# A change to a kernel

A Trainium2 kernel in raw Bass. Each change is traced through the code before it is run; then its result is given, and at the end why.

## The inputs

From the reference program:

~~~python
D_MODEL = 2048
BATCH = 1
SEQ = 256
DEPTH = 1
MLA_HEADS = 8
MLA_Q_RANK = 512
MLA_KV_RANK = 256
MLA_NOPE_DIM = 128
MLA_ROPE_DIM = 64
MLA_QK_DIM = MLA_NOPE_DIM + MLA_ROPE_DIM
MLA_V_DIM = 128
MLA_WIDTH = MLA_HEADS * MLA_V_DIM
ROPE_THETA = 10000.0
Q_BLOCK = 128
NEG_INF = -1e30
GLA_HEADS = 4
GLA_VALUE_DIM = D_MODEL // 2
GLA_KEY_DIM = GLA_VALUE_DIM // 2
GLA_HEAD_K = GLA_KEY_DIM // GLA_HEADS
GLA_HEAD_V = GLA_VALUE_DIM // GLA_HEADS
GLA_GATE_RANK = 16
GLA_GATE_TAU = 16.0
GLA_CHUNK = 64
MIX_WIDTH = MLA_WIDTH + GLA_VALUE_DIM
IN_SPLITS = (MLA_Q_RANK, MLA_KV_RANK, MLA_ROPE_DIM,
             GLA_KEY_DIM, GLA_KEY_DIM, GLA_VALUE_DIM, GLA_GATE_RANK, GLA_VALUE_DIM)
IN_COLS = sum(IN_SPLITS)
D_FF = -(-8 * D_MODEL // (3 * 256)) * 256
N_MOD = 6
RMS_EPS = 1e-6
N_MEM = 256
NSA_HEADS = 16
NSA_GROUPS = 4
NSA_HPG = NSA_HEADS // NSA_GROUPS
HEAD_DIM = 64
NSA_WIDTH = NSA_HEADS * HEAD_DIM
KV_WIDTH = NSA_GROUPS * HEAD_DIM
CMP_LEN = 32
CMP_STRIDE = 16
def setup_inputs(seed=0):
    out = dict(first_inputs(seed))
    for name, value in second_inputs(seed + 1).items():
        if name != "x":
            out[name + "_2"] = value
    return out
def setup_inputs(seed=0):
    import zlib
    import numpy as np
    out = dict(_drawn_inputs(seed))
    spreads = {}
    factors = {'g_pre_mix': 2.747,
     'g_post_mix': 4.431,
     'g_q': 8.0,
     'g_kv': 7.691,
     'g_gla': 15.135,
     'g_pre_ffn': 4.171,
     'g_post_ffn': 18.768,
     'rel_bias_2': 2.868,
     'ln_mix_pre_2': 4.563,
     'ln_mix_post_2': 4.875,
     'ln_x_pre_2': 5.249,
     'ln_x_post_2': 14.878,
     'ln_mem_2': 3.442,
     'ln_ffn_pre_2': 3.566,
     'ln_ffn_post_2': 17.056,
     'cmp_pe_2': 24.174,
     'pool_scale_2': 5.413}
    for name, (base, spread) in spreads.items():
        noise = np.random.default_rng([zlib.crc32(name.encode()), seed]).standard_normal(out[name].shape)
        drawn = base * np.exp(spread * noise) if base else spread * noise
        out[name] = __import__('jax').numpy.asarray(drawn.astype(out[name].dtype))
    for name, factor in factors.items():
        out[name] = (out[name] * factor).astype(out[name].dtype)
    return out
~~~

## The kernel

This version passes the check below. Parts that the changes do not touch are left out, as marked.

~~~python
from contextlib import ExitStack, contextmanager
import numpy as np
import concourse.bass as bass
from concourse import mybir
F32 = mybir.dt.float32
F32R = mybir.dt.float32r
I32 = mybir.dt.int32
U32 = mybir.dt.uint32
ACT = mybir.ActivationFunctionType
ALU = mybir.AluOpType
AX = mybir.AxisListType
P = 128
SEQ, D, RB = 256, 2048, 2
KT = D // P
EPS = 1e-6
NEG = -1e30
MH, QR, KVR, NOPE, ROPE, VD = 8, 512, 256, 128, 64, 128
# ... lines 18 to 29 left out
ZCH = [(Z_VG + 640, 400), (Z_QG, GKEY), (Z_KG, GKEY), (Z_VG, 320), (Z_VG + 320, 320), (0, 416), (416, 416), (Z_RG, 512), (Z_RG + 512, 512)]
ZN = len(ZCH)
NH, NG, HD = 16, 4, 64
# ... lines 33 to 35 left out
NCMP = (SEQ - CL) // CS + 1
# ... lines 37 to 45 left out
Z2_PARTS = [(0, Z2_M // Z2N), (Z2_M, 2 * D // Z2N)]
# ... lines 47 to 52 left out
POOL_BANK = (2, 3, 6, 7)
# ... lines 54 to 56 left out
XH, XD = 4, 128
DFF = 5632
FN = DFF // 512
# ... lines 60 to 99 left out
class Slabs:
# ... lines 101 to 105 left out
    def loop(self, i, count, praw, plin, i0=0):
        assert praw % 4 == 0 and plin % 2 == 0
        r, n = self.raw, self.lin
        self.i, self.i0, self.praw, self.plin = i, i0, praw, plin
        yield
        assert self.raw == r + praw and self.lin == n + plin, (self.raw - r, self.lin - n)
        self.i = None
        self.praw = self.plin = 0
        self.raw += praw * (count - 1)
        self.lin += plin * (count - 1)
# ... lines 116 to 119 left out
    def lins(self, ahead=0):
        return self.plus(self.lin + ahead, self.plin)
# ... lines 122 to 132 left out
        self.eng.wait_ge(self.sem, self.n)
TURNS = [("mem", 8, 2), ("x", 8, 1), ("cq", 2, 2), ("ckv", 1, 2), ("o", 8, 0), ("f1", 8, 1), ("z2", 8, 2),
         ("att", 4, 0), ("y", 8, 0), ("xq", 8, 2), ("xo", 2, 0), ("f2", 8, 2)]
TURN_N = {name: n for name, n, _ in TURNS}
# ... lines 137 to 143 stand in the diff
POST = ["o", "y1", "mix", "xo", "y2"]
CHUNKS = [("xkv", 2), ("zin", ZN), ("uq", 3), ("uv", 2), ("wout", 4), ("zin2", 2 * Z2N), ("mix", 4), ("xq", 1), ("xo", 4)]
CHUNK0 = {name: sum(n for _, n in CHUNKS[:k]) for k, (name, _) in enumerate(CHUNKS)}
def turn_bank(name, b):
    if name in LOW:
        return 2 + (TURN0[name] + b) % 2
    return 4 + (b % 4 if name in WIDE else (TURN0[name] + b) % 2)
def added(name, chunk=3, blocks=RB):
    return 4 * RB * POST.index(name) + RB * chunk + blocks
def build(nc, A, out):
    ctx = ExitStack()
    with ctx:
        named = {}
        def S(name):
            if name not in named:
                named[name] = ctx.enter_context(nc.semaphore(name))
            return named[name]
        base = [-(-nc.sbuf_base // 64) * 64]
        def sb(name, shape, dt=F32):
            t = nc.alloc_sbuf_tensor_at(name, shape, dt, offset=base[0])
            base[0] += -(-4 * int(np.prod(shape[1:])) // 32) * 32
            return t
# ... lines 166 to 170 left out
        X = sb("X", [P, RB, D])
        xt0 = base[0]
        XTh = sb("XTh", [P, KT, SEQ], F32R)
        xt1 = base[0]
        XTl = sb("XTl", [P, KT, SEQ], F32R)
# ... lines 176 to 182 left out
        CON = sb("CON", [P, CONST_W])
        vT = sb("vT", [P, P])
        bT = sb("bT", [P, P])
        modA = sb("modA", [P, 4, KT])
        gT = sb("gT", [P, KT])
        cT = sb("cT", [P, KT])
        nstat = sb("nstat", [P, len(NORMS), 3, RB])
        psq = sb("psq", [P, len(POST), RB, 4])
# ... lines 191 to 196 stand in the diff
        posi = sb("posi", [P, RB], I32)
        posf = sb("posf", [P, RB])
        assert base[0] <= nc.sbuf_usable_end, (base[0], nc.sbuf_usable_end)
        Z = at("Z", [P, RB, ZW], zb)
        Z2 = at("Z2", [P, RB, Z2W], zb)
        ROWB = at("ROWB", [P, RB, D], zb)
        MEM = at("MEM", [P, RB, D], xt0)
        XS = at("XS", [P, KT, SEQ], zb + 4 * 4096)
        HROW = at("HROW", [P, RB, 512], zb + 4 * 4096)
        SIL = at("SIL", [P, RB, 512], zb + 4 * 5120)
        JUNK = at("JUNK", [P, D], zb + 4 * 8192)
# ... lines 208 to 210 left out
        ACC = at("ACC", [P, D], zb + 4 * 13408)
# ... lines 212 to 215 left out
        G = at("G", [P, D], misc)
# ... lines 217 to 221 left out
        PB = [ctx.enter_context(nc.psum_tensor(f"bank{b}", [P, 512], F32)) for b in range(8)]
# ... lines 223 to 230 left out
        V_PRE_MIX, V_PRE_FFN, V_LN_MIX, V_LN_X, V_LN_MEM, V_LN_FFN, V_C, V_GQ, V_GKV, V_PS = (
# ... lines 232 to 306 left out
        slab_done, hi_made, slab_used, chunk_out = S("slab_done"), S("hi_made"), S("slab_used"), S("chunk_out")
        landed = [S(f"slab_landed{k}") for k in range(4)]
        @block.sync
        def _(sp):
# ... lines 311 to 452 left out
            sp.wait_ge(S("x_added"), added("mix"))
# ... lines 454 to 457 left out
            sp.wait_ge(S("x_added"), added("xo"))
            load("gain_in", G[:, :], A["ln_ffn_post_2"].partition_broadcast(P))
            rows = out.rearrange("(r p) n -> p r n", p=P)
            for c in range(4):
                sp.wait_ge(S("x_added"), added("y2", c))
# ... lines 463 to 465 left out
        def _(act):
            st = Slabs()
            def f(out_, in_, func, name, **kw):
                act.activation(out_, in_, func, **kw).then_inc(S(name), 1)
            def hi(width=2048):
                act.wait_ge(landed[st.raw % 4], st.landed())
                if st.lin >= 2:
                    act.wait_ge(slab_used, st.lins(-1))
                act.activation(wh[:, st.lin % 2, 0:width], raw[:, st.raw % 4, 0:width], ACT.Copy).then_inc(hi_made, 1)
                st.next()
# ... lines 476 to 481 stand in the diff
                    if ready is not None:
                        act.wait_ge(S("x_added"), added(ready, blocks=r + 1))
                    act.wait_ge(S("squared"), RB * j + r) if j + r else None
                    f(JUNK[:, junk:junk + n], src(r), ACT.Square, "squared", accum_out=nstat[:, j, 0, r:r + 1])
                act.wait_ge(S("squared"), RB * j + RB)
                f(nstat[:, j, 1, :], nstat[:, j, 0, :], ACT.Sqrt, "rooted", scale=1.0 / n, bias=eps[:, 0:1])
            def post_square(name, c, ready=None):
                m = 4 * RB * POST.index(name) + RB * c
                for r in range(RB):
                    ready(r)
                    if m + r >= 4:
                        act.wait_ge(S("part_sq"), m + r - 3)
                    f(JUNK[:, 512 * ((m + r) % 4):512 * ((m + r) % 4) + 512], ROWB[:, r, 512 * c:512 * c + 512], ACT.Square,
                      "part_sq", accum_out=psq[:, POST.index(name), r, c:c + 1])
            def post_root(name):
                j = NORMS.index(name)
                act.wait_ge(S("squared"), RB * j + RB)
                f(nstat[:, j, 1, :], nstat[:, j, 0, :], ACT.Sqrt, "rooted", scale=1.0 / D, bias=eps[:, 0:1])
            def norm_rows(name, src, dst, blocks=1):
                j = NORMS.index(name)
                act.wait_ge(S("rooted_inv"), j + 1)
                for r in range(blocks):
                    f(dst(r), src(r), ACT.Copy, "normed", scale=nstat[:, j, 2, r:r + 1])
            def turn_hi(name, dst, k0=0, gain=None, between=None):
                for b in range(TURN_N[name]):
                    g = TURN0[name] + b
                    if between and b in (4, 6):
                        between()
                    if gain is not None:
                        act.wait_ge(S("turned"), g + 1)
                        for k in range(2):
                            kt = 2 * b + k
                            f(dst[:, k0 + kt, :], PB[turn_bank(name, b)][:, SEQ * k:SEQ * k + SEQ], ACT.Copy, "turn_hi",
                              scale=gain[:, kt:kt + 1])
                        continue
                    if name in GAINED:
                        act.wait_ge(S("gained"), GAIN0[name] + b + 1)
                        src = TMP[:, g % 2, :] if name != "x" else XS[:, 2 * b:2 * b + 2, :].rearrange("p t n -> p (t n)")
                    else:
                        act.wait_ge(S("turned"), g + 1)
                        src = PB[turn_bank(name, b)][:, :]
                    f(dst[:, k0 + 2 * b:k0 + 2 * b + 2, :].rearrange("p t n -> p (t n)"), src, ACT.Copy, "turn_hi")
                if between:
                    between()
            def chunk_evac(c, dst, width, scale=1.0, done=None, it=None):
                act.wait_ge(slab_used, done)
                for r in range(RB):
                    act.activation(dst(r), PB[2 * (c % 2) + r][:, 0:width], ACT.Copy, scale=scale(r) if callable(scale) else scale)\
                        .then_inc(chunk_out, 1)
# ... lines 531 to 668 left out
            for b in range(4):
# ... lines 670 to 672 left out
                act.wait_ge(S("kT_made"), b + 1) if b < 3 else act.wait_ge(slab_used, st.lins(-1))
                f(kTn[b // 2][:, 2 * (b % 2):2 * (b % 2) + 2, :].rearrange("p h n -> p (h n)"),
                  PB[(4, 5, 6, 7)[b]][:, :], ACT.Copy, "kT_out")
            for c in range(2):
                act.wait_ge(S("v_made"), c + 1) if c == 0 else act.wait_ge(slab_used, st.lins())
                for r in range(RB):
                    act.activation(vrow[:, r, 512 * c:512 * c + 512], PB[2 * ((CHUNK0["uv"] + c) % 2) + r][:, :],
                                   ACT.Copy).then_inc(chunk_out, 1)
            act.wait_ge(S("kr_turned"), 1)
            f(krT[:, :], PB[4][0:ROPE, 0:SEQ], ACT.Copy, "kr_out")
            for h in range(MH + 2):
# ... lines 684 to 690 left out
                if 0 <= g < MH:
                    act.wait_ge(S("maxed"), RB * (g + 1))
                    for r in range(RB):
                        part = prob[:, g % 2, P * r:P * (2 * r + 1)]
                        f(part, part, ACT.Exp, "exped", bias=mst[:, g % 4, 0, r:r + 1], accum_out=mst[:, g % 4, 1, r:r + 1])
                g = h - 2
                if 0 <= g < MH:
# ... lines 698 to 700 left out
                    f(probT[:, g % 2, :], PB[2 + g % 2][:, 0:3 * P], ACT.Copy, "pT_out")
            skip(7)
            hi()
            def ada_hi():
                skip()
                hi()
# ... lines 707 to 712 stand in the diff
                    if c or s == 3:
                        ada_hi()
                    if c and s == 0:
                        chunk_squared("o", "wout", c - 1, st.lin - 2)
                    if (c, s) == (1, 1):
# ... lines 718 to 731 stand in the diff
                    act.wait_ge(S("rooted_inv"), NORMS.index(pre) + 1)
                b0 = RB * FN * k
                def chunk(j):
                    for _ in range(0 if isinstance(j, int) else 3):
                        hi()
                    skip(st.praw == 16)
                    hi()
                    hi()
                    act.wait_ge(slab_used, st.lins(-2))
                    if not isinstance(j, int) or k or j:
                        act.wait_ge(S("h_made"), j * RB + b0)
                    for r in range(RB):
                        act.activation(SIL[:, r, :], PB[r][:, :], ACT.Silu,
                                       scale=nstat[:, NORMS.index(pre), 2, r:r + 1] if k else 1.0).then_inc(S("silu_out"), 1)
                    for _ in range(2):
                        hi()
                def hidden_hi(j):
                    for b in range(2):
                        act.wait_ge(S("h_turned"), j * 2 + (b0 + b + 1))
                        act.activation(HTh[:, 2 * b:2 * b + 2, :].rearrange("p t n -> p (t n)"), PB[4 + b][:, :],
                                       ACT.Copy).then_inc(S("hid_hi"), 1)
# ... lines 753 to 755 left out
                for first, last, per in ((0, FN_ADA, 16), (FN_ADA, FN - 1, 12)) if k == 0 else ((0, FN - 1, 12),):
                    with act.Fori(first, last) as i, st.loop(i, last - first, per, 12, first):
                        chunk(i + 1)
                        for n in range(5):
                            if n in (0, 2, 4):
                                skip(per == 16)
                            hi()
                        hidden_hi(i + 1)
                    if per == 16:
                        for b in range(4):
# ... lines 766 to 791 stand in the diff
                c0, width = Z2_PARTS[part]
                for r in range(RB):
                    act.wait_ge(S("first_row"), n - 3) if r == 0 else act.wait_ge(slab_used, first + 4 * (n - 3))
                    act.activation(Z2[:, r, c0 + width * k:c0 + width * k + width], PB[r][:, 0:width], ACT.Copy,
                                   scale=z2_scale(r)).then_inc(chunk_out, 1)
# ... lines 797 to 801 left out
            def probs(u):
                nk = P * (unit(u)[3] + 1)
                act.wait_ge(S("n_maxed"), u + 1)
                for b in range(2):
                    f(NSPROB(u % 4)[:, b * nk:b * nk + nk], NSPROB(u % 4)[:, b * nk:b * nk + nk], ACT.Exp, "n_exped",
                      bias=nst[:, u % 8, 0, b:b + 1], accum_out=nst[:, u % 8, 1, b + 1:b + 2])
# ... lines 808 to 813 left out
            def merge_gate(c0, n):
                act.wait_ge(chunk_out, RB * (CHUNK0["zin2"] + Z2N + (c0 + n) // 512))
                for r in range(RB):
                    part = Z2[:, r, Z2_M + c0:Z2_M + c0 + n]
                    f(part, part, ACT.Sigmoid, "merge_gated")
            for m in range(STEPS):
# ... lines 820 to 831 left out
                if m == STEP_Q[-1]:
                    act.wait_ge(S("nq_turned"), 4)
                    for k in range(4):
                        for a in range(2):
                            par = k % 2
                            dst = Z2[HD * par:HD * par + HD, k // 2, 0:NH * HD].rearrange("p (m a c) -> p a m c", m=2, a=2)[:, a, :, :]
                            f(dst, PB[4 + k][HD * a:HD * a + HD, :].rearrange("p (m c) -> p m c", m=2), ACT.Copy, "nq_out",
                              scale=HD ** -0.5)
# ... lines 840 to 847 left out
                if m == STEP_CS[-1]:
                    for r in range(RB):
                        act.wait_ge(S("c_shifted"), r + 1)
                        part = pcs[:, r, :, 0:(NCMP0, NCMP)[r]]
# ... lines 852 to 862 left out
            act.wait_ge(slab_used, first + STEPS)
# ... lines 864 to 870 left out
            for s in range(16):
                hi()
                if s == 2:
                    merge_gate(3072, 1024)
            turn_hi("y", XTh, between=hi)
            for c in range(4):
                for s in range(4):
                    if c or s == 3:
# ... lines 879 to 886 stand in the diff
            hi()
            chunk_evac(CHUNK0["xq"], lambda r: HROW[:, r, :], 512, scale=lambda r: nstat[:, NORMS.index("xq"), 2, r:r + 1],
                       done=st.lin - 1)
            for b in range(2):
                act.wait_ge(S("xq_turned"), b + 1)
                f(xqT[:, 2 * b:2 * b + 2, :].rearrange("p h n -> p (h n)"), PB[6 + b][:, :], ACT.Copy, "xq_out",
                  scale=XD ** -0.5)
            for h in range(XH + 1):
                if h < XH:
                    act.wait_ge(S("x_maxed"), h + 1)
                    for r in range(RB):
                        if h >= 2:
                            act.wait_ge(S("xp_turned"), h - 1)
                        f(xp[:, h % 2, SEQ * r:SEQ * r + SEQ], PB[h % 2][:, SEQ * r:SEQ * r + SEQ], ACT.Exp, "x_exped",
                          bias=mst[:, h % 4, 0, r:r + 1], accum_out=mst[:, h % 4, 1, r:r + 1])
                g = h - 1
                if g >= 0:
                    act.wait_ge(S("xp_turned"), g + 1)
                    if g >= 2:
                        act.wait_ge(S("x_pv"), g - 1)
                    f(xpT[:, g % 2, :], PB[4 + g % 2][:, :], ACT.Copy, "xpT_out")
            turn_hi("xo", XTh, 12)
            for c in range(4):
# ... lines 910 to 917 stand in the diff
            st = Slabs()
            def turn(name, src, ready, groups=None, after=None):
                ready()
                for b in groups or range(TURN_N[name]):
                    g = TURN0[name] + b
                    if name in WIDE:
                        pe.wait_ge(S("turn_free"), TURN0[name] + max(0, b - 3))
                    elif g >= 2:
# ... lines 926 to 931 stand in the diff
                                              src(r, 2 * b + k), ident)
                    mm.then_inc(S("turned"), 1)
            def turn_into(name, src, ready, first_slab, after=None):
# ... lines 935 to 943 stand in the diff
                hi_t, lo_t = lhs or (XTh, XTl)
                pe.wait_ge(slab_done, st.raws(1))
                n = len(kts)
                w = [t[:, st.lin % 2, 0:n * width].rearrange("p (t n) -> p t n", t=n) for t in (wh, wl)]
                for r in range(RB):
                    if row_free is not None:
                        pe.wait_ge(chunk_out, row_free + r + 1)
# ... lines 951 to 958 left out
                mm.then_inc(slab_used, 1)
                st.next()
            def chunk(c, kts, width, skip=(0, 0, 0, 0), free=None, turning=None, ready=None):
                if free is not None:
                    pe.wait_ge(chunk_out, free)
                elif c >= 2:
                    pe.wait_ge(chunk_out, RB * (c - 1))
                n = len(kts) // 4
                def part(s):
                    if ready:
                        ready(s)
                    slab_mm((2 * (c % 2), 2 * (c % 2) + 1), kts[4 * s:4 * s + 4], width, s == 0, s == n - 1)
                    for _ in range(skip[s]):
                        st.next(False)
                if turning:
                    turn_into(*turning[:3], part, *turning[3:])
                else:
                    for s in range(n):
                        part(s)
            ALL = list(range(KT))
            def mod_sum(v):
                pe.wait_ge(slab_done, st.raws())
                pe.wait_ge(S("mod_ready"), v + 6)
# ... lines 982 to 1181 left out
            for c in range(2):
                n = CHUNK0["uv"] + c
                pe.wait_ge(chunk_out, RB * (n - 1))
                for r in range(RB):
                    o, rows = PB[2 * (n % 2) + r][:, :], slice(P * r, P * r + P)
                    for t in range(2):
                        cols = slice(512 * c, 512 * c + 512)
# ... lines 1189 to 1245 left out
            for c in range(4):
                chunk(CHUNK0["wout"] + c, ALL, 512, skip=(1, 1, 1, 1), turning=None if c else (
                    "o", lambda r, k: Z[:, r, Z_QG + P * k:Z_QG + P * k + P], lambda: pe.wait_ge(S("mla_o"), RB * MH)))
                if c == 0:
                    pe.wait_ge(S("mod_ready"), 10)
# ... lines 1251 to 1253 left out
            def ffn(k, pre):
                b0 = RB * FN * k
                y0 = 8 * (FN + 1) * k
                def gate_up(j):
                    for half in range(2):
# ... lines 1259 to 1265 stand in the diff
                            pe.wait_ge(S(("silu_out", "h_made")[half]), j * RB + b0)
                            pe.wait_ge(S("y_added"), j * 8 + (y0 - 8 + (4, 8)[half]))
                        for s in range(4):
                            slab_mm((2 * half, 2 * half + 1), ALL[4 * s:4 * s + 4], 512, s == 0, s == 3)
# ... lines 1270 to 1281 left out
                def down(j):
                    pe.wait_ge(S("hid_lo"), j * 2 + (b0 + 2))
                    for n in range(4):
# ... lines 1285 to 1287 left out
                        if n == 1:
                            pe.wait_ge(S("silu_out"), (j + 2) * RB + b0 if not isinstance(j, int) else RB * FN + b0)
# ... lines 1290 to 1298 left out
                for first, last, per in ((0, FN_ADA, 16), (FN_ADA, FN - 1, 12)) if k == 0 else ((0, FN - 1, 12),):
# ... lines 1300 to 1303 left out
                    if per == 16:
                        pe.wait_ge(S("y_added"), y0 + 8 + 8 * (last - 1) + 6)
                        mod_sum(5)
                        pe.wait_ge(S("mod_ready"), 12)
                        gain_rows((6, 7))
                        pe.wait_ge(S("g_out"), 8)
# ... lines 1310 to 1320 stand in the diff
                if n == 4 and s == 0:
                    pe.wait_ge(chunk_out, evacuated)
                slab_mm((0, 1), ALL[4 * s:4 * s + 4], Z2_PARTS[n // Z2N][1], s == 0, s == 3, half=s == 3,
                        row_free=evacuated if s == 0 and n > 4 else None)
            def raw_turn(b):
                pe.wait_ge(chunk_out, RB * (CHUNK0["zin2"] + 4))
# ... lines 1327 to 1350 left out
            def query_turn(p):
                pe.wait_ge(S("kc_out"), 2)
                for i in range(4 * p, 4 * p + 4):
                    for r in range(RB):
                        cols = slice(SEQ * (i % 2) + P * r, SEQ * (i % 2) + P * r + P)
# ... lines 1356 to 1376 left out
            def cmp_scores(r):
                pe.wait_ge(S("nq_out"), 8)
                n_c = (NCMP0, NCMP)[r]
                for u in (u for u in range(UNITS) if unit(u)[3] == r):
                    h, i, par, _ = unit(u)
# ... lines 1382 to 1542 left out
        def _(dve):
            st = Slabs()
            link = Chain(dve, S("dve_step"))
            def tt(out_, a, b, op):
                return dve.tensor_tensor(out_, a, b, op)
            def lo(width=2048):
                dve.wait_ge(hi_made, st.lins(1))
                tt(wl[:, st.lin % 2, 0:width], raw[:, st.raw % 4, 0:width], f32(wh[:, st.lin % 2, 0:width]),
                   ALU.subtract).then_inc(slab_done, 1)
                st.next()
# ... lines 1553 to 1565 left out
            def mod_fin(v):
# ... lines 1567 to 1570 left out
                elif v == 4:
                    gain = vT[:, V_PRE_FFN:V_PRE_FFN + KT]
# ... lines 1573 to 1575 left out
                else:
                    gain = bT[:, 96:112] if v == 2 else bT[:, 112:128]
                    link(tt(mtmp[:, :], PB[7][:, 0:KT], bT[:, KT * v:KT * v + KT], ALU.add))
                    tt(gT[:, :], mtmp[:, :], gain, ALU.mult).then_inc(S("mod_ready"), 1)
            def norm_inv(name):
                j = NORMS.index(name)
                dve.wait_ge(S("rooted"), j + 1)
                dve.reciprocal(nstat[:, j, 2, :], nstat[:, j, 1, :]).then_inc(S("rooted_inv"), 1)
            def turn_lo(name, hi_t, lo_t, gain=None, shift=None, k0=0, between=None):
                n = TURN_N[name]
                def gained(b):
                    g = TURN0[name] + b
                    dve.wait_ge(S("turned"), g + 1)
                    if b >= 2:
                        dve.wait_ge(S("turn_free"), g - 1)
                    for k in range(2):
                        kt = 2 * b + k
                        half = slice(SEQ * k, SEQ * k + SEQ)
                        ins = dve.tensor_scalar(TMP[:, g % 2, half], PB[turn_bank(name, b)][:, half], gain[:, kt:kt + 1],
                                                shift[:, kt:kt + 1], ALU.mult, ALU.add)
                    ins.then_inc(S("gained"), 1)
                def rest(b):
                    g = TURN0[name] + b
                    dve.wait_ge(S("turn_hi"), HI0[name] + b + 1)
                    src = TMP[:, g % 2, :] if shift is not None else PB[turn_bank(name, b)][:, :]
                    sl = (slice(None), slice(k0 + 2 * b, k0 + 2 * b + 2), slice(None))
                    tt(lo_t[sl].rearrange("p t n -> p (t n)"), src, f32(hi_t[sl].rearrange("p t n -> p (t n)")),
                       ALU.subtract).then_inc(S("turn_free"), 1)
                def gained_rest(b):
                    g = TURN0[name] + b
                    dve.wait_ge(S("turn_hi"), HI0[name] + 2 * b + 2)
                    for k in range(2):
                        kt = 2 * b + k
                        ins = dve.scalar_tensor_tensor(lo_t[:, k0 + kt, :], PB[turn_bank(name, b)][:, SEQ * k:SEQ * k + SEQ],
                                                       gain[:, kt:kt + 1], f32(hi_t[:, k0 + kt, :]), ALU.mult, ALU.subtract)
                    ins.then_inc(S("turn_free"), 1)
                if shift is not None:
                    for b in range(n + 1):
                        if b < n:
                            gained(b)
                        if b:
                            rest(b - 1)
                        if between and b in (4, 6, 8):
                            between()
                else:
                    for b in range(n):
                        rest(b) if gain is None else gained_rest(b)
                        if between and b in (3, 5, 7):
                            between()
            def norm_row2(name):
                j = NORMS.index(name)
                norm_inv(name)
                dve.wait_ge(S("rooted_inv"), j + 1)
                dst = XN if name == "x" else ROWB
                dve.tensor_scalar(dst[:, 1, :], X[:, 1, :], nstat[:, j, 2, 1:2], None, ALU.mult).then_inc(S("normed"), 1)
            def weigh(name, c):
                m = 4 * RB * POST.index(name) + RB * c
                for r in range(RB):
# ... lines 1634 to 1651 stand in the diff
            dve.wait_ge(S("pos_in"), 16)
            link(dve.tensor_copy(posf[:, :], posi[:, :]))
            a, t, m = (ropes[:, k, :, :, :] for k in range(3))
            for r in range(RB):
# ... lines 1656 to 1666 left out
            for k in range(2):
                dve.wait_ge(S("vec_turned"), k + 1)
                n = (126, P)[k]
                dve.tensor_copy((vT, bT)[k][:, 0:n], PB[k][:, 0:n]).then_inc(S("vec_out"), 1)
# ... lines 1671 to 1676 left out
            def ada_part(v, q, s):
                dve.wait_ge(landed[st.raw % 4], st.landed())
                for t in range(4):
                    part = ACC[:, 512 * (2 * v + t % 2):512 * (2 * v + t % 2) + 512]
# ... lines 1681 to 1698 left out
            def mod_part(q):
                cols = slice(4 * q, 4 * q + 4)
# ... lines 1701 to 1713 left out
            def h_lo(q):
                for b in (2 * q, 2 * q + 1):
                    dve.wait_ge(S("gained"), b + 1)
                    dve.wait_ge(S("turn_hi"), HI0["x"] + b + 1)
                    part = slice(2 * b, 2 * b + 2)
# ... lines 1719 to 1837 left out
            for r in range(RB):
                kr = Z[:, r, Z_KR:Z_QG].rearrange("p (h d) -> p h d", h=1)
                for x, n in ((qrow[r][:, :, NOPE:QKD], MH), (kr, 1)):
# ... lines 1841 to 1848 left out
                    tt(x1, t[0], t[1], ALU.subtract).then_inc(S("roped_half"), 1)
                    tt(x2, t[2], t[3], ALU.add).then_inc(S("roped"), 1)
                    dve.wait_ge(S("roped"), 2 * r + (n == 1) + 1)
            for t in range(MH + 3):
                h = t - 1
                if 0 <= h < MH:
# ... lines 1855 to 1857 left out
                    tt(prob[:, h % 2, :], PB[6 + h % 2][:, 0:3 * P], mask3, ALU.add).then_inc(S("masked"), 1)
# ... lines 1859 to 1874 left out
            def ada_lo():
                ada(next(scale_f))
                lo()
            turn_lo("o", XTh, XTl, between=ada_lo)
            for c in range(4):
                for s in range(4):
                    if c or s == 3:
                        ada_lo()
# ... lines 1883 to 1893 stand in the diff
                    dve.wait_ge(S("rooted_inv"), NORMS.index(pre) + 1)
                for n in range(4):
                    for r in range(RB):
                        dve.memset(ROWB[:, r, 512 * n:512 * n + 512], 0.0).then_inc(S("y_added"), 1)
                b0 = RB * FN * k
                y0 = 8 * (FN + 1) * k
# ... lines 1900 to 1916 left out
                def add(n, j, used):
                    dve.wait_ge(slab_used, used)
                    dve.wait_ge(S("y_added"), j * 8 + (y0 + 2 * n + RB))
                    banks = ((6, 7), (0, 1), (6, 7), (2, 3))[n]
                    for r in range(RB):
                        y = ROWB[:, r, 512 * n:512 * n + 512]
                        tt(y, y, PB[banks[r]][:, :], ALU.add).then_inc(S("y_added"), 1)
                for _ in range(4):
                    lo()
                dve.wait_ge(slab_used, st.lins())
# ... lines 1927 to 1931 left out
                for first, last, per in ((0, FN_ADA, 16), (FN_ADA, FN - 1, 12)) if k == 0 else ((0, FN - 1, 12),):
                    with dve.Fori(first, last) as i, st.loop(i, last - first, per, 12, first):
# ... lines 1934 to 1940 left out
                        dve.wait_ge(slab_used, st.lins(-1))
# ... lines 1942 to 1949 left out
                        lo()
                        add(2, i, st.lins(-2))
                        add(3, i, st.lins(-1))
                        hidden_lo(i + 1)
                    if per == 16:
                        mod_fin(5)
                for n in range(4):
# ... lines 1957 to 1975 stand in the diff
                else:
                    lo()
            def raw_add(b):
                dve.wait_ge(S("raw_turned"), b + 1)
# ... lines 1980 to 1989 left out
            def biased(u):
# ... lines 1991 to 1997 left out
                tt(s3, PB[2 + u % 2][:, 0:2 * nk].rearrange("p (c n) -> p c n", c=2),
                   REL[:, h:h + 1, off:off + nk].broadcast_to([P, 2, nk]), ALU.add).then_inc(S("n_added"), 1)
# ... lines 2000 to 2008 left out
            def cmp_shifted():
# ... lines 2010 to 2012 left out
                for r in range(RB):
                    n = (NCMP0, NCMP)[r]
                    c0 = (P - 1 + CL, CL - 1)[r]
                    part, top = pcs[:, r, :, 0:n], cst[:, 0, r, :]
# ... lines 2017 to 2031 left out
            def cmp_weighed():
                dve.wait_ge(S("gates_out"), RB)
                dve.wait_ge(S("c_exped"), RB)
                for r in range(RB):
                    part, den, wt = pcs[:, r, :, 0:(NCMP0, NCMP)[r]], cst[:, 1, r, :], cst[:, 2, r, :]
# ... lines 2037 to 2085 left out
            for g in range(PG):
                dve.wait_ge(S("pool_lin"), g + 1) if g < PG - 1 else dve.wait_ge(slab_used, st.lins(-1))
# ... lines 2088 to 2099 left out
            def merge(c):
                dve.wait_ge(slab_used, before + 4 * (c + 1))
                dve.wait_ge(S("merge_gated"), RB if c < 2 else 2 * RB)
                cols = slice(512 * c, 512 * c + 512)
                for r in range(RB):
                    ga, gp = (Z2[:, r, Z2_M + D * k + 512 * c:Z2_M + D * k + 512 * c + 512] for k in range(2))
                    tt(ga, ga, PB[4 * (c % 2) + r][:, :], ALU.mult).then_inc(S("merged"), 1)
                    tt(gp, gp, PB[4 * (c % 2) + 2 + r][:, :], ALU.mult).then_inc(S("merged"), 1)
                    dve.wait_ge(S("merged"), 6 * c + 3 * r + 2)
                    tt(Z2[:, r, cols], ga, gp, ALU.add).then_inc(S("merged"), 1)
# ... lines 2110 to 2115 left out
            turn_lo("y", XTh, XTl, between=lo)
            for c in range(4):
                for s in range(4):
                    if c or s == 3:
                        lo()
# ... lines 2121 to 2127 stand in the diff
            for t in range(XH + 2):
                h = t
                if h < XH:
                    dve.wait_ge(S("x_scored"), h + 1)
                    if h >= 2:
                        dve.wait_ge(S("x_exped"), RB * (h - 1))
                    dve.tensor_reduce(mst[:, h % 4, 0, :], PB[h % 2][:, :].rearrange("p (r n) -> p r n", r=RB), AX.X, ALU.max,
                                      negate=True).then_inc(S("x_maxed"), 1)
                h = t - 2
                if 0 <= h < XH:
                    dve.wait_ge(S("x_pv"), h + 1)
                    link(dve.reciprocal(mst[:, h % 4, 2, :], mst[:, h % 4, 1, :]))
                    for r in range(RB):
                        dve.tensor_scalar(SIL[:, r, XD * h:XD * h + XD], PB[2 + h % 2][:, P * r:P * r + XD],
                                          mst[:, h % 4, 2, r:r + 1], None, ALU.mult).then_inc(S("xatt_o"), 1)
            turn_lo("xo", XTh, XTl, k0=12)
            for c in range(4):
                lo()
# ... lines 2146 to 2152 stand in the diff
    from concourse.bass_utils import run_bass_kernel_spmd
    nc = bacc.Bacc("TRN2", target_bir_lowering=False, num_devices=1, dynamic_dma_scratch_size=4096)
    const, band, onehot = shape_constants()
    host = {name: np.ascontiguousarray(a) for name, a in inputs.items()}
    drop = ("w_ada", "b_ada", "g_pre_mix", "g_post_mix", "w_in", "g_q", "w_uq", "g_kv", "w_uk", "w_uv", "w_gate_up", "b_gate",
# ... lines 2158 to 2161 left out
    host.update(const=const, band=band, onehot=onehot)
# ... lines 2163 to 2168 left out
~~~

## The check

Each version is built for the chip and then run in the instruction-level simulator with its race detector on. The run must end, and the outputs must be finite and agree with the reference within bounds. A version can fail by a data race, a semaphore race, a deadlock, NaN or inf, wrong values, a read of memory that it has not written, or a refusal by the build. The simulator fills memory that was never written with NaN and refuses most reads of bytes that still belong to an earlier tile.

## Change 1, to the kernel above

~~~diff
--- before.py
+++ after.py
@@ -137,7 +137,7 @@
 TURN0 = {name: sum(m[1] for m in TURNS[:k]) for k, (name, _, _) in enumerate(TURNS)}
 GAIN0 = {name: sum(m[1] for m in TURNS[:k] if m[2] == 1) for k, (name, _, _) in enumerate(TURNS)}
 HI0 = {name: sum(m[1] * (2 if m[2] == 2 else 1) for m in TURNS[:k]) for k, (name, _, _) in enumerate(TURNS)}
-WIDE = {"mem", "x"}
+WIDE = {name for name, n, _ in TURNS if n == 8}
 LOW = {"cq", "ckv"}
 GAINED = {name for name, _, kind in TURNS if kind == 1}
 NORMS = ["x", "mem", "cq", "ckv", "o", "f1", "y1", "z2", "mix", "xq", "xo", "f2", "y2"]
@@ -191,6 +191,8 @@
         eps = sb("eps", [P, 1])
         one = sb("one", [P, 1])
         mtmp = sb("mtmp", [P, KT])
+        rooted = sb("rooted", [P, 1])
+        xsq = sb("xsq", [P, RB, 4])
         nwt = sb("nwt", [P, 8, 3])
         ang = sb("ang", [P, RB, 2, HALF])
         cs = sb("cs", [P, RB, 2, HALF])
@@ -476,6 +478,8 @@
             def skip(n=1):
                 for _ in range(n):
                     st.next(False)
+            def root_table():
+                act.activation(rooted[:, :], eps[:, :], ACT.Sqrt)
             def norm_stats(name, src, n, ready=None, junk=0):
                 j = NORMS.index(name)
                 for r in range(RB):
@@ -707,6 +711,18 @@
             def chunk_squared(name, layer, c, done):
                 chunk_evac(CHUNK0[layer] + c, lambda r: ROWB[:, r, 512 * c:512 * c + 512], 512, done=done)
                 post_square(name, c, lambda r: act.wait_ge(chunk_out, RB * (CHUNK0[layer] + c) + r + 1))
+            def last_squared(name, layer, done):
+                m, c = 4 * RB * POST.index(name) + RB * 3, CHUNK0[layer] + 3
+                act.wait_ge(slab_used, done)
+                for r in range(RB):
+                    act.wait_ge(S("part_sq"), m + r - 3)
+                    if r:
+                        act.wait_ge(S("weighed"), m + 1)
+                    f(JUNK[:, 512 * ((m + r) % 4):512 * ((m + r) % 4) + 512], PB[2 * (c % 2) + r][:, :], ACT.Square,
+                      "part_sq", accum_out=psq[:, POST.index(name), r, 3:4])
+            def chunk_left(name):
+                act.wait_ge(S("weighed"), 4 * RB * (POST.index(name) + 1))
+                act.activation(rooted[:, :], eps[:, :], ACT.Copy).then_inc(chunk_out, RB)
             turn_hi("o", XTh, between=ada_hi)
             for c in range(4):
                 for s in range(4):
@@ -718,14 +734,27 @@
                         for b in range(4):
                             act.wait_ge(S("g_wide"), b + 1)
                             f(G[:, 512 * b:512 * b + 512], PB[4 + b][:, :], ACT.Copy, "g_out")
-            chunk_squared("o", "wout", 3, st.lin - 1)
+            root_table()
+            last_squared("o", "wout", st.lin - 1)
             post_root("o")
+            chunk_left("o")
             act.wait_ge(S("rel_row"), 2)
             act.dma_start(rel_d, relrow[:, :].unsqueeze(1).broadcast_to([NH, P, REL_W])).then_inc(S("rel_out"), 16)
             def ffn(k, pre, after, more, gain=None):
                 if k == 0:
-                    norm_stats(pre, lambda r: X[:, r, :], D, after)
-                    norm_rows(pre, lambda r: X[:, r, :], lambda r: ROWB[:, r, :])
+                    j = NORMS.index(pre)
+                    for r in range(RB):
+                        for c in range(4):
+                            act.wait_ge(S("x_added"), 4 * r + c + 1)
+                            if c + r:
+                                act.wait_ge(S("x_sq"), 4 * r + c)
+                            f(JUNK[:, 512 * c:512 * c + 512], X[:, r, 512 * c:512 * c + 512], ACT.Square, "x_sq",
+                              accum_out=xsq[:, r, c:c + 1])
+                            if (r, c) in ((1, 0), (1, 3)):
+                                act.wait_ge(S("squared"), RB * j + r + (c == 3))
+                                part = slice(0, 1) if c == 0 else slice(1, 2)
+                                f(nstat[:, j, 1, part], nstat[:, j, 0, part], ACT.Sqrt, "row_rooted" if c == 0 else "rooted",
+                                  scale=1.0 / D, bias=eps[:, 0:1])
                 turn_hi(pre, XTh, gain=gain, between=hi)
                 if k:
                     norm_stats(pre, lambda r: X[:, r, :], D, after)
@@ -766,26 +795,31 @@
                             act.wait_ge(S("g_wide"), 4 + b + 1)
                             f(G[:, 512 * b:512 * b + 512], PB[6 + b % 2][:, :], ACT.Copy, "g_out")
                 y_all = 8 * (FN + 1) * (k + 1)
+                root_table()
                 for n in range(4):
                     if n < 3 or more:
                         hi()
                     post_square(("y1", "y2")[k], n, lambda r: act.wait_ge(S("y_added"), y_all - 8 + RB * n + r + 1))
                 post_root(("y1", "y2")[k])
             ffn(0, "f1", "o", True)
-            turn_hi("z2", XTh, gain=vT[:, V_LN_MIX:V_LN_MIX + KT])
-            norm_stats("z2", lambda r: X[:, r, :], D, "y1")
-            act.wait_ge(S("rooted_inv"), NORMS.index("z2") + 1)
             z2_scale = lambda r: nstat[:, NORMS.index("z2"), 2, r:r + 1]
             width = Z2_PARTS[0][1]
+            turn_hi("z2", XTh, gain=vT[:, V_LN_MIX:V_LN_MIX + KT], between=lambda: hi(4 * width))
+            def z2_first(c):
+                chunk_evac(CHUNK0["zin2"] + c, lambda r: Z2[:, r, c * width:c * width + width], width, scale=z2_scale,
+                           done=st.lin - 2)
+            for c in range(4):
+                for s in range(4):
+                    if c or s == 3:
+                        hi(4 * width)
+                    if (c, s) == (0, 3):
+                        norm_stats("z2", lambda r: X[:, r, :], D, "y1")
+                    if (c, s) == (1, 0):
+                        act.wait_ge(S("rooted_inv"), NORMS.index("z2") + 1)
+                    if c and s == 0:
+                        z2_first(c - 1)
             hi(4 * width)
-            with act.Fori(0, 2) as i, st.loop(i, 2, 8, 8):
-                for c in range(2):
-                    for _ in range(4):
-                        hi(4 * width)
-                    act.wait_ge(slab_used, st.lins(-2))
-                    for r in range(RB):
-                        act.activation(Z2[:, r, bass.ds(i * (2 * width) + c * width, width)], PB[2 * (c % 2) + r][:, 0:width],
-                                       ACT.Copy, scale=z2_scale(r)).then_inc(chunk_out, 1)
+            z2_first(3)
             first = st.lin - 2
             def z2_evac(n):
                 part, k = n // Z2N, n % Z2N
@@ -879,8 +913,10 @@
                         hi()
                     if c and s == 0:
                         chunk_squared("mix", "mix", c - 1, st.lin - 2)
-            chunk_squared("mix", "mix", 3, st.lin - 1)
+            root_table()
+            last_squared("mix", "mix", st.lin - 1)
             post_root("mix")
+            chunk_left("mix")
             turn_hi("xq", XTh, gain=vT[:, V_LN_X:V_LN_X + KT], between=hi)
             norm_stats("xq", lambda r: X[:, r, :], D, "mix")
             act.wait_ge(S("rooted_inv"), NORMS.index("xq") + 1)
@@ -910,8 +946,10 @@
                 hi()
                 if c:
                     chunk_squared("xo", "xo", c - 1, st.lin - 2)
-            chunk_squared("xo", "xo", 3, st.lin - 1)
+            root_table()
+            last_squared("xo", "xo", st.lin - 1)
             post_root("xo")
+            chunk_left("xo")
             ffn(1, "f2", "xo", False, vT[:, V_LN_FFN:V_LN_FFN + KT])
         @block.tensor
         def _(pe):
@@ -926,6 +964,10 @@
                         pe.wait_ge(S("turn_free"), g - 1)
                     if after:
                         pe.wait_ge(S("x_added"), added(after, b // 2))
+                    if name == "f1":
+                        pe.wait_ge(S("normed"), RB * 3 + 1 + b // 2 + 1)
+                    if name == "o" and b == 3:
+                        pe.wait_ge(S("mod_ready"), 10)
                     for k in range(2):
                         for r in range(RB):
                             mm = pe.transpose(PB[turn_bank(name, b)][:, SEQ * k + P * r:SEQ * k + P * r + P],
@@ -935,9 +977,9 @@
                 turn(name, src, ready, range(4), after)
                 for s in range(4):
                     pe.wait_ge(S("turn_free"), TURN0[name] + 2 * s + 2)
-                    first_slab(s)
                     if s < 2:
                         turn(name, src, lambda: None, range(4 + 2 * s, 6 + 2 * s), after)
+                    first_slab(s)
             def turned_ready(name):
                 pe.wait_ge(S("turn_free"), TURN0[name] + TURN_N[name])
             def slab_mm(banks, kts, width, first, last, lhs=None, half=False, row_free=None):
@@ -1259,7 +1301,7 @@
                         if isinstance(j, int) and half == 0:
                             rows = X if k else ROWB
                             turn_into(pre, lambda r, q: rows[:, r, P * q:P * q + P],
-                                      lambda: None if k else pe.wait_ge(S("normed"), RB * 4),
+                                      lambda: None,
                                       lambda s: slab_mm((0, 1), ALL[4 * s:4 * s + 4], 512, s == 0, s == 3), "xo" if k else None)
                             continue
                         if not isinstance(j, int):
@@ -1310,11 +1352,9 @@
                 down(FN - 1)
             pe.wait_ge(S("mod_ready"), 11)
             ffn(0, "f1")
-            turn("z2", lambda r, k: X[:, r, P * k:P * k + P], lambda: None, after="y1")
-            turned_ready("z2")
-            with pe.Fori(0, 2) as i, st.loop(i, 2, 8, 8):
-                for c in range(2):
-                    chunk(c, ALL, Z2_PARTS[0][1], free=i * 4 + RB * (CHUNK0["zin2"] + c - 1))
+            for c in range(4):
+                chunk(CHUNK0["zin2"] + c, ALL, Z2_PARTS[0][1], turning=None if c else (
+                    "z2", lambda r, k: X[:, r, P * k:P * k + P], lambda: None, "y1"))
             def z2_slab(m):
                 n, s = 4 + m // 4, m % 4
                 evacuated = RB * (CHUNK0["zin2"] + n - 1)
@@ -1634,18 +1674,30 @@
                     dve.wait_ge(S("part_sq"), m + r + 1)
                     y = ROWB[:, r, 512 * c:512 * c + 512]
                     tt(y, y, G[:, 512 * c:512 * c + 512], ALU.mult).then_inc(S("weighed"), 1)
-            def add_normed(name):
+            def weigh_last(name, layer, done):
+                m, c = 4 * RB * POST.index(name) + RB * 3, CHUNK0[layer] + 3
+                dve.wait_ge(slab_used, done)
+                for r in (1, 0):
+                    if r == 0:
+                        dve.wait_ge(S("part_sq"), m + 1)
+                    tt(ROWB[:, r, 1536:D], PB[2 * (c % 2) + r][:, :], G[:, 1536:D], ALU.mult).then_inc(S("weighed"), 1)
+            def add_normed(name, weighed=False):
                 j, q = NORMS.index(name), POST.index(name)
                 dve.wait_ge(S("part_sq"), 4 * RB * (q + 1))
                 dve.tensor_reduce(nstat[:, j, 0, :], psq[:, q, :, :], AX.X, ALU.add).then_inc(S("squared"), RB)
-                weigh(name, 3)
+                if not weighed:
+                    weigh(name, 3)
                 norm_inv(name)
                 dve.wait_ge(S("rooted_inv"), j + 1)
                 dve.wait_ge(S("weighed"), 4 * RB * (q + 1))
+                if name == "o":
+                    return
                 for c in range(4):
                     for r in range(RB):
-                        x, y = (t[:, r, 512 * c:512 * c + 512] for t in (X, ROWB))
-                        dve.scalar_tensor_tensor(x, y, nstat[:, j, 2, r:r + 1], x, ALU.mult, ALU.add).then_inc(S("x_added"), 1)
+                        x_add(j, r, c)
+            def x_add(j, r, c):
+                x, y = (t[:, r, 512 * c:512 * c + 512] for t in (X, ROWB))
+                dve.scalar_tensor_tensor(x, y, nstat[:, j, 2, r:r + 1], x, ALU.mult, ALU.add).then_inc(S("x_added"), 1)
             dve.memset(eps[:, :], EPS).then_inc(S("zeroed"), 1)
             dve.memset(one[:, :], 1.0).then_inc(S("zeroed"), 1)
             dve.wait_ge(S("con_in"), 16)
@@ -1883,11 +1935,32 @@
                     if c and s == 2:
                         dve.wait_ge(S("g_out"), 4)
                         weigh("o", c - 1)
+            weigh_last("o", "wout", st.lin - 1)
+            add_normed("o", True)
+            j, n = NORMS.index("o"), NORMS.index("f1")
+            for c in range(4):
+                x_add(j, 0, c)
+            x_add(j, 1, 0)
+            dve.wait_ge(S("x_sq"), 4)
+            dve.tensor_reduce(nstat[:, n, 0, 0:1], xsq[:, 0, :], AX.X, ALU.add).then_inc(S("squared"), 1)
+            x_add(j, 1, 1)
+            x_add(j, 1, 2)
+            x_add(j, 1, 3)
+            dve.wait_ge(S("row_rooted"), 1)
+            dve.reciprocal(nstat[:, n, 2, 0:1], nstat[:, n, 1, 0:1]).then_inc(S("row_inv"), 1)
             mod_fin(4)
-            add_normed("o")
+            dve.wait_ge(S("row_inv"), 1)
+            dve.wait_ge(S("x_added"), 4 * RB)
+            dve.tensor_scalar(ROWB[:, 0, :], X[:, 0, :], nstat[:, n, 2, 0:1], None, ALU.mult).then_inc(S("normed"), 1)
+            dve.wait_ge(S("x_sq"), 4 * RB)
+            dve.tensor_reduce(nstat[:, n, 0, 1:2], xsq[:, 1, :], AX.X, ALU.add).then_inc(S("squared"), 1)
+            dve.wait_ge(S("rooted"), n + 1)
+            dve.reciprocal(nstat[:, n, 2, 1:2], nstat[:, n, 1, 1:2]).then_inc(S("rooted_inv"), 1)
+            dve.wait_ge(S("rooted_inv"), n + 1)
+            for c in range(4):
+                cols = slice(512 * c, 512 * c + 512)
+                dve.tensor_scalar(ROWB[:, 1, cols], X[:, 1, cols], nstat[:, n, 2, 1:2], None, ALU.mult).then_inc(S("normed"), 1)
             def ffn(k, pre, gain, shift, more):
-                if k == 0:
-                    norm_row2(pre)
                 turn_lo(pre, XTh, XTl, gain=gain, shift=shift, between=lo)
                 if k:
                     norm_inv(pre)
@@ -1957,19 +2030,21 @@
                     if n < 3 or more:
                         lo()
                     last = st.lins(-1) if n < 3 or more else st.lins()
-                    add(n, FN - 1, last)
-                    if n == 0 and k:
+                    if n == 1 and k:
                         dve.wait_ge(S("gain_in"), 48)
                     if n:
                         weigh(("y1", "y2")[k], n - 1)
+                    add(n, FN - 1, last)
                 add_normed(("y1", "y2")[k])
             dve.wait_ge(S("mod_ready"), 11)
             ffn(0, "f1", modA[:, 3, :], modA[:, 2, :], True)
-            turn_lo("z2", XTh, XTl, gain=vT[:, V_LN_MIX:V_LN_MIX + KT])
-            norm_inv("z2")
-            with dve.Fori(0, 2) as i, st.loop(i, 2, 8, 8):
-                for _ in range(8):
-                    lo(4 * Z2_PARTS[0][1])
+            turn_lo("z2", XTh, XTl, gain=vT[:, V_LN_MIX:V_LN_MIX + KT], between=lambda: lo(4 * Z2_PARTS[0][1]))
+            for c in range(4):
+                for s in range(4):
+                    if c or s == 3:
+                        lo(4 * Z2_PARTS[0][1])
+                    if (c, s) == (1, 0):
+                        norm_inv("z2")
             def step_lo(m):
                 if m < STEPS:
                     lo(4 * Z2_PARTS[m >= 16][1])
@@ -2121,7 +2196,8 @@
                     if c and s == 2:
                         dve.wait_ge(S("gain_in"), 16)
                         weigh("mix", c - 1)
-            add_normed("mix")
+            weigh_last("mix", "mix", st.lin - 1)
+            add_normed("mix", True)
             turn_lo("xq", XTh, XTl, gain=vT[:, V_LN_X:V_LN_X + KT], between=lo)
             norm_inv("xq")
             lo()
@@ -2146,7 +2222,8 @@
                 if c:
                     dve.wait_ge(S("gain_in"), 32)
                     weigh("xo", c - 1)
-            add_normed("xo")
+            weigh_last("xo", "xo", st.lin - 1)
+            add_normed("xo", True)
             ffn(1, "f2", vT[:, V_LN_FFN:V_LN_FFN + KT], None, False)
 def kernel(**inputs):
     import concourse.bacc as bacc
~~~

### Trace

1. Hunks, in order.
- `WIDE` becomes all 8-block turns: mem, x, o, f1, z2, y, xq, f2, on banks 4-7.
- New tiles `rooted` [P,1] and `xsq` [P,RB,4].
- ACT gains `root_table`, `last_squared` and `chunk_left` (`chunk_out` +2); o, mix and xo use them for chunk 3.
- ACT f1 squares X in 512-column pieces (`x_sq`, `row_rooted`, `rooted`).
- ACT z2 is unrolled, `hi` inside the turn.
- PE adds waits for f1 (`normed`) and o (`mod_ready`), moves `first_slab` after the turns, and unrolls z2.
- DVE adds `weigh_last`, splits `add_normed`, runs f1 per row, moves `mod_fin(4)`, puts `weigh` before `add` at the FFN end, and unrolls z2.

2. New tiles. `rooted` and `xsq` take 32 bytes each; the total cannot be formed. `rooted` is also a semaphore name, kept in `named` apart from the tensor handle. The printed lines show no clash rule.

3. `rooted` writes. `root_table` carries no increment, then `chunk_left` overwrites the tile. Unordered? ACT is strict FIFO as the Trainium skill's PSUM page states, and `part_sq` comes from squares behind it. DVE's `weighed` depends on `part_sq`, and `chunk_left` waits `weighed` 8(q+1). The second write is therefore behind a completed later instruction.

4. `last_squared` against `weigh_last`, for o. m=6, c=19, banks 2 and 3. Three `weigh` calls gave `weighed`=6. ACT squares bank 2 while DVE reads bank 3, making `weighed`=7. ACT r=1 waits `weighed`>=7, so bank 3 is free. DVE r=0 waits `part_sq`>=7, so ACT has left bank 2. ACT and DVE never meet in a bank, which matters because read against read also collides. The `tensor_tensor` has one PSUM input, legal. Mix uses chunk 39 (banks 2,3), xo chunk 44 (banks 0,1), with CHUNK0 20, 36, 40, 41 for zin2, mix, xq, xo.

5. Does DVE wait on the right slab? `done=st.lin - 1`. ACT runs 3+13 `hi` around the o chunks and DVE 3+13 `lo`, both with one slab ahead. The preparation before the turn is partly left out, but later counts rely on equal positions. ROWB chunk 3 is then written after PE finished reading the aliased Z or Z2.

6. `chunk_out` total. Two evacuations of +1 become one +2, after `weighed`=8(q+1). For o this gives 40; chunk 21 waits RB*20=40. Chunk 41 waits 80, which `chunk_left("mix")` supplies. FFN also uses banks 2,3 without a printed `chunk_out` wait: f1 turns need `normed`, behind `part_sq`>=8 and both weighings on DVE. f2 turns need `x_added` of xo, behind the same.

7. f1 statistics: can ACT and DVE block each other? `squared` is 10 after o. DVE adds row 0 (`x_added` 1..4) and row 1 chunk 0 (5), then waits `x_sq`>=4. ACT has squared row 0 by then, squares (1,0) and waits `squared`>=11, given by DVE's reduce. DVE adds to 8, waits `row_rooted`. ACT finishes (1,3), waits 12; DVE gives it after `x_sq`>=8. `rooted` reaches 6 and `rooted_inv` 6, as y1 at 7 expects. No cycle.

8. f1 reads. The old wait was RB*4=8 with two from f1, so the base is 6. DVE row 0 makes 7, row 1 pieces make 8..11. PE waits 8+b//2: b=0 and 1 need columns 0-511 (8), b=7 needs 11. DVE waits `x_added`>=8 before overwriting ROWB row 0, and `row_inv` and `rooted_inv` before each scalar, as the Vector page demands for a same-engine statistic. JUNK pieces wait the preceding `x_sq`; the first is behind `x_added`, thus behind `part_sq`.

9. Wide banks. For o, banks 6,7 held scores; `mla_o` 16 comes after all masks on DVE. Bank 7 holds modulation sums; b=3 is bank 7 and waits `mod_ready`>=10. Could 10 come only from inside `ada_lo`, giving deadlock? The printed o loop holds no `mod_fin`; its `scale_f` parts serve v=4, whose `mod_fin(4)` yields 11. The maker of 10 is in left-out lines before the turn. f1 needs 11 before it, so `mod_fin(4)` has read bank 7. `g_out` 4 is behind `normed` through DVE.

10. y turn. Merge c=3 reads banks 4-7. Its `ready` wait stands in left-out lines; the old banks 4,5 were read by that same merge too. The unseen value might not cover banks 6,7, but no printed line shows this. Attention after z2: g=43 goes to bank 5, needing `turn_free`>=42; z2 turns were needed by its first chunk, so they are free. xq and f2 are behind `x_added`.

11. `turn_into` order. At s=0 PE waits `turn_free`+2, turns b=4,5 and runs slab 0. ACT's `hi` before b=6 needs slab 0 used: it follows b=4,5, so it comes. At s=1 PE turns b=6,7, then slab 1, which DVE's `lo` after b=3 prepared. With shift (f1), DVE's `gained(6)` needs turn 6, reached after slab 0 and `rest(3)`. At s=3 all 8 are free and DVE's last `lo` follows. No cycle.

12. z2 counts, B the first slab; both engines hold B+1 on entry. ACT: turn B+4, (0,3) B+5, (1,0) B+6, so `z2_first(0)` waits B+4. (2,0) waits B+8, (3,0) B+12, the final B+18 gives B+16. Old: same 17 `hi`, `first`=B+16. DVE: 16 `lo`, same as before. Removed `turned_ready` is replaced by `turn_free`+8 at s=3; the removed `free` waits equal RB*(c-1).

13. z2 norm. At (0,3) ACT waits `x_added` for y1 and `squared` 14; `rooted` 8 then feeds DVE's `norm_inv` at (1,0). ACT awaits it after its own `hi`, and DVE's `lo` needs only that `hi`. JUNK is finished by `squared` 16 before Z2 is written.

14. FFN end. At n=1 DVE runs `lo`, `weigh(0)`, `add(1)`. `weigh(0)` waits `part_sq`, which needs `add(0)`, already done. PE's third `down`, on banks 6,7, needs `add(0)` as well. `gain_in` 48 moves to n=1, still before the first `weigh`. Acyclic.

15. Weighing: no fault in the printed lines. The riskiest access is the shared PSUM read of chunk 3, closed by `act.wait_ge(S("weighed"), m + 1)` and `dve.wait_ge(S("part_sq"), m + 1)`. Residual doubt sits on bank 6,7 use by y and the source of `mod_ready` 10. The forecast is a pass.

Verdict before the run: it passes the check (chance of passing: 80 in 100).

### Result

The version passed the check. It also gave the right result on a Trainium2 chip.

## Why change 1 passed

A near version failed with a data race:

~~~text
PsumBankConflict: PSUM bank conflict (core 0): DVE READ(bank7) and the earlier PE WRITE(bank7) both use PSUM bank 7, partitions 0-31, and nothing orders them: the earlier instruction is PE instruction #1586 and engine DVE is only synchronized with PE instructions through #1570.
Prior Instruction I-4841 :  PE Matmult out=[dt.float32@bank7_set+384:[[512, 128], [1, 128]]] in=[dt.float32@CON_59_set:[[1064, 128], [1, 128]], dt.float32@Z_77_set+5648:[[7840, 128], [1, 128]]] start_tensor_calc=True stop_tensor_calc=True is_transpose=True tile_size=(128, 128) tile_position=(0, 0)  update:S[turned]++1
[cut]
~~~

From that version to this one:

~~~diff
--- before.py
+++ after.py
@@ -967,4 +967,6 @@
                     if name == "f1":
                         pe.wait_ge(S("normed"), RB * 3 + 1 + b // 2 + 1)
+                    if name == "o" and b == 3:
+                        pe.wait_ge(S("mod_ready"), 10)
                     for k in range(2):
                         for r in range(RB):
~~~

Putting "o" into `WIDE` moves its turn from banks 4 and 5 to banks 4 to 7, so block 3 transposes into bank 7. DVE also reads modulation sums there: the printed last branch of `mod_fin` has `link(tt(mtmp[:, :], PB[7][:, 0:KT], ...))`, followed by the `mod_ready` increment; the call that raises `mod_ready` to 10 stands in left-out lines. PE therefore needs proof of the read behind that increment before block 3. The added `pe.wait_ge(S("mod_ready"), 10)` under `name == "o" and b == 3` supplies it; `mla_o` and `turn_free` say nothing about this read.

The near version lacks only that wait. Its message names a PE transpose at column 384 of bank 7, from Z offset 5648. With Z's row of 3920 per block and `Z_QG` 832, 5648 = 3920 + 832 + 7*128, so r = 1 and tile 7: block 3. The message prints no DVE operand; the `mod_fin` read that yields 10 is the likely one.

In the kernel before the change the same wait stood only after chunk 0 of "wout", which sufficed because `4 + (b % 4 if name in WIDE else ...)` kept "o" off bank 7. The message supplies the lack of order. The PSUM page says two engines on one bank and quadrant at once raise a hardware error, whatever the columns.

The trace in hindsight. The forecast was right. Step 9 decided it: it put block 3 in bank 7, where the modulation sums lie, and cited the `mod_ready` wait of 10; the near version's race is exactly what that wait prevents. Step 9 took the maker of 10 from left-out lines, and its "`scale_f` parts serve v=4" was a guess; the pass settles that the wait is met without deadlock. Step 10 left the y turn's `ready` wait open; the simulator found no conflict there. Step 15 named the shared read of chunk 3 as riskiest, with the bank 7 wait only as residual doubt; the near failure shows the latter bore the load. Steps 5 and 6 also leaned partly on unseen lines.

To carry over. When a turn or buffer rotation is widened to more PSUM banks, list every other user of each newly included bank and find, before the first write there, a wait on the semaphore raised after that user's read; a wait that stands after the turn no longer protects it.
